# FFN loop: new homes for the value convolution and GELU output in the first pairs, and a reordered last trip and tail on the Activation engine

A Trainium2 kernel in raw Bass, reviewed for correctness before it was run.

## The reference

~~~python
import math
import jax, jax.numpy as jnp
from jax import lax
import numpy as np
D_MODEL = 1024
BATCH = 1
SEQ = 512
DEPTH = 1
DEC_BATCH = 8
DEC_SEQ = 8
PAST_LEN = 4096
PAGE_SIZE = 128
N_META = 16
D_LRU = 1024
LRU_BLOCKS = 16
LRU_BW = D_LRU // LRU_BLOCKS
LRU_CONV = 4
LRU_C = 8.0
ML_HEADS = 4
D_ML = 1024
ML_DH = D_ML // ML_HEADS
MLSTM_CHUNK = 64
D_FF = 2816
FFN_CONV = 3
N_IN = D_LRU + 4 * D_ML + 2 * ML_HEADS + 2 * D_MODEL
EPS = 1e-6
kernel_name = "hawk_mlstm_parallel_gated_convffn_step"
def rms_norm(x, g):
    xf = x.astype(jnp.float32)
    out = xf * lax.rsqrt(jnp.mean(xf * xf, axis=-1, keepdims=True) + EPS)
    return (out * g.astype(jnp.float32)).astype(x.dtype)
def causal_dwconv(u, buf, w, b):
    L = u.shape[1]
    W = w.shape[0]
    full = jnp.concatenate([buf.astype(u.dtype), u], axis=1)
    out = b + sum(full[:, j:j + L] * w[j] for j in range(W))
    return out, full[:, L:]
def rg_lru(x, h0, w_r, b_r, w_i, b_i, lam):
    B, L, C = x.shape
    xb = x.reshape(B, L, LRU_BLOCKS, LRU_BW)
    r = jax.nn.sigmoid(jnp.einsum('blnc,ncd->blnd', xb, w_r).reshape(B, L, C) + b_r)
    i = jax.nn.sigmoid(jnp.einsum('blnc,ncd->blnd', xb, w_i).reshape(B, L, C) + b_i)
    log_a = -LRU_C * r.astype(jnp.float32) * jax.nn.softplus(-lam.astype(jnp.float32))
    a = jnp.exp(log_a)
    inp = jnp.sqrt(-jnp.expm1(2.0 * log_a)) * (i * x).astype(jnp.float32)
    def step(h, t):
        a_t, u_t = t
        h = a_t * h + u_t
        return h, h
    h_last, hs = lax.scan(step, h0.astype(jnp.float32),
                          (jnp.swapaxes(a, 0, 1), jnp.swapaxes(inp, 0, 1)))
    return jnp.swapaxes(hs, 0, 1).astype(x.dtype), h_last
def mlstm_chunk(carry, inp):
    C, n, m = carry
    q, k, v, ig, lf = inp
    L = q.shape[2]
    b = jnp.cumsum(lf, axis=-1)
    causal = jnp.tril(jnp.ones((L, L), dtype=bool))
    dmat = jnp.where(causal, b[..., :, None] - b[..., None, :] + ig[..., None, :], -jnp.inf)
    inter = b + m[..., None]
    m_t = jnp.maximum(jnp.max(dmat, axis=-1), inter)
    w = jnp.exp(dmat - m_t[..., None])
    s = jnp.einsum('bhtd,bhsd->bhts', q, k) * w
    e_int = jnp.exp(inter - m_t)
    num = jnp.einsum('bhts,bhsv->bhtv', s, v) + e_int[..., None] * jnp.einsum('bhtd,bhdv->bhtv', q, C)
    den = jnp.sum(s, axis=-1) + e_int * jnp.einsum('bhtd,bhd->bht', q, n)
    h = num / jnp.maximum(jnp.abs(den), jnp.exp(-m_t))[..., None]
    bL = b[..., -1]
    g = bL[..., None] - b + ig
    m_new = jnp.maximum(bL + m, jnp.max(g, axis=-1))
    decay = jnp.exp(bL + m - m_new)
    wk = jnp.exp(g - m_new[..., None])
    C_new = decay[..., None, None] * C + jnp.einsum('bhs,bhsd,bhsv->bhdv', wk, k, v)
    n_new = decay[..., None] * n + jnp.einsum('bhs,bhsd->bhd', wk, k)
    return (C_new, n_new, m_new), h
def mlstm_seq(q, k, v, ig, lf, C, n, m, lead):
    B, H, Ltot, _ = q.shape
    carry = (C, n, m)
    outs = []
    if lead > 0:
        carry, h0 = mlstm_chunk(carry, (q[:, :, :lead], k[:, :, :lead], v[:, :, :lead],
                                        ig[:, :, :lead], lf[:, :, :lead]))
        outs.append(h0)
    T = Ltot - lead
    cs = math.gcd(T, MLSTM_CHUNK)
    nc = T // cs
    def to_chunks(a):
        a = a[:, :, lead:]
        a = a.reshape(a.shape[:2] + (nc, cs) + a.shape[3:])
        return jnp.moveaxis(a, 2, 0)
    carry, hs = lax.scan(mlstm_chunk, carry,
                         (to_chunks(q), to_chunks(k), to_chunks(v), to_chunks(ig), to_chunks(lf)))
    hs = jnp.moveaxis(hs, 0, 2).reshape(B, H, T, v.shape[-1])
    outs.append(hs)
    return jnp.concatenate(outs, axis=2), carry
def conv_ffn(xn, buf, w_up, cw, cb, w_down):
    up = xn @ w_up
    upc, new_buf = causal_dwconv(up, buf, cw, cb)
    val, gate = jnp.split(upc, 2, axis=-1)
    return (jax.nn.gelu(gate) * val) @ w_down, new_buf
def block(x, lead, st, lp):
    lru_conv_buf, lru_h, C, n, m, ffn_buf = st
    sdt = lru_h.dtype
    B, L, _ = x.shape
    xn = rms_norm(x, lp['norm1_g'])
    z = xn @ lp['w_in'] + lp['b_in']
    sizes = [D_LRU, D_ML, D_ML, D_ML, D_ML, ML_HEADS, ML_HEADS, D_MODEL]
    u, q, k, v, o, ipre, fpre, ga, gb = jnp.split(z, np.cumsum(sizes).tolist(), axis=-1)
    uc, new_lru_conv = causal_dwconv(u, lru_conv_buf, lp['lru_conv_w'], lp['lru_conv_b'])
    ha, new_lru_h = rg_lru(uc, lru_h, lp['lru_w_r'], lp['lru_b_r'], lp['lru_w_i'], lp['lru_b_i'], lp['lru_lambda'])
    def heads(a):
        return a.reshape(B, L, ML_HEADS, ML_DH).transpose(0, 2, 1, 3).astype(jnp.float32)
    qh = heads(q) * (ML_DH ** -0.5)
    kh = heads(k)
    vh = heads(v)
    ig = ipre.astype(jnp.float32).transpose(0, 2, 1)
    lf = jax.nn.log_sigmoid(fpre.astype(jnp.float32)).transpose(0, 2, 1)
    hb, (Cn, nn_, mn) = mlstm_seq(qh, kh, vh, ig, lf, C.astype(jnp.float32), n.astype(jnp.float32),
                                  m.astype(jnp.float32), lead)
    hb = hb.transpose(0, 2, 1, 3)
    hb = hb * lax.rsqrt(jnp.mean(hb * hb, axis=-1, keepdims=True) + EPS)
    hb = (hb.reshape(B, L, D_ML) * lp['mlstm_head_g'].astype(jnp.float32)).astype(x.dtype) * jax.nn.sigmoid(o)
    merged = jax.nn.sigmoid(ga) * (ha @ lp['w_branch_a']) + jax.nn.sigmoid(gb) * (hb @ lp['w_branch_b'])
    x = x + merged @ lp['w_out']
    f, new_ffn = conv_ffn(rms_norm(x, lp['norm2_g']), ffn_buf, lp['w_up'], lp['ffn_conv_w'],
                          lp['ffn_conv_b'], lp['w_down'])
    x = x + f
    return x, (new_lru_conv.astype(sdt), new_lru_h.astype(sdt), Cn.astype(sdt), nn_.astype(sdt),
               mn.astype(sdt), new_ffn.astype(sdt))
def setup_inputs(seed: int = 0) -> dict:
    key = jax.random.key(seed)
    ks = jax.random.split(key, 32)
    def nrm(k, shape, s):
        return jax.random.normal(k, shape, jnp.float32) * s
    f_off = D_LRU + 4 * D_ML + ML_HEADS
    b_in = nrm(ks[11], (DEPTH, N_IN), 0.01)
    b_in = b_in.at[:, f_off:f_off + ML_HEADS].add(jnp.linspace(3.0, 6.0, ML_HEADS))
    a0 = jax.random.uniform(ks[18], (DEPTH, D_LRU), jnp.float32, minval=0.9, maxval=0.999)
    s0 = a0 ** (1.0 / LRU_C)
    lru_lambda = jnp.log(s0) - jnp.log1p(-s0)
    return {
        "x_prompt": nrm(ks[0], (BATCH, SEQ, D_MODEL), 1.0),
        "x_sample": nrm(ks[1], (DEC_BATCH, DEC_SEQ, D_MODEL), 1.0),
        "state_lru_conv": nrm(ks[2], (DEPTH, DEC_BATCH, LRU_CONV - 1, D_LRU), 1.0),
        "state_lru_h": nrm(ks[3], (DEPTH, DEC_BATCH, D_LRU), 0.5),
        "state_mlstm_C": nrm(ks[4], (DEPTH, DEC_BATCH, ML_HEADS, ML_DH, ML_DH), 0.05),
        "state_mlstm_n": nrm(ks[5], (DEPTH, DEC_BATCH, ML_HEADS, ML_DH), 0.05),
        "state_mlstm_m": nrm(ks[6], (DEPTH, DEC_BATCH, ML_HEADS), 1.0),
        "state_ffn_conv": nrm(ks[7], (DEPTH, DEC_BATCH, FFN_CONV - 1, 2 * D_FF), 1.0),
        "meta_tokens": nrm(ks[8], (N_META, D_MODEL), 1.0),
        "norm1_g": 1.0 + nrm(ks[9], (DEPTH, D_MODEL), 0.02),
        "w_in": nrm(ks[10], (DEPTH, D_MODEL, N_IN), D_MODEL ** -0.5),
        "b_in": b_in,
        "lru_conv_w": nrm(ks[12], (DEPTH, LRU_CONV, D_LRU), LRU_CONV ** -0.5),
        "lru_conv_b": nrm(ks[13], (DEPTH, D_LRU), 0.01),
        "lru_w_r": nrm(ks[14], (DEPTH, LRU_BLOCKS, LRU_BW, LRU_BW), LRU_BW ** -0.5),
        "lru_b_r": nrm(ks[15], (DEPTH, D_LRU), 0.01),
        "lru_w_i": nrm(ks[16], (DEPTH, LRU_BLOCKS, LRU_BW, LRU_BW), LRU_BW ** -0.5),
        "lru_b_i": nrm(ks[17], (DEPTH, D_LRU), 0.01),
        "lru_lambda": lru_lambda,
        "mlstm_head_g": 1.0 + nrm(ks[19], (DEPTH, D_ML), 0.02),
        "w_branch_a": nrm(ks[20], (DEPTH, D_LRU, D_MODEL), D_LRU ** -0.5),
        "w_branch_b": nrm(ks[21], (DEPTH, D_ML, D_MODEL), D_ML ** -0.5),
        "w_out": nrm(ks[22], (DEPTH, D_MODEL, D_MODEL), D_MODEL ** -0.5),
        "norm2_g": 1.0 + nrm(ks[23], (DEPTH, D_MODEL), 0.02),
        "w_up": nrm(ks[24], (DEPTH, D_MODEL, 2 * D_FF), D_MODEL ** -0.5),
        "ffn_conv_w": nrm(ks[25], (DEPTH, FFN_CONV, 2 * D_FF), FFN_CONV ** -0.5),
        "ffn_conv_b": nrm(ks[26], (DEPTH, 2 * D_FF), 0.01),
        "w_down": nrm(ks[27], (DEPTH, D_FF, D_MODEL), D_FF ** -0.5),
        "final_g": 1.0 + nrm(ks[28], (D_MODEL,), 0.02),
    }
def reference(x_prompt, x_sample, state_lru_conv, state_lru_h, state_mlstm_C, state_mlstm_n,
              state_mlstm_m, state_ffn_conv, meta_tokens, norm1_g, w_in, b_in, lru_conv_w, lru_conv_b,
              lru_w_r, lru_b_r, lru_w_i, lru_b_i, lru_lambda, mlstm_head_g, w_branch_a, w_branch_b,
              w_out, norm2_g, w_up, ffn_conv_w, ffn_conv_b, w_down, final_g):
    dt = x_prompt.dtype
    bp = x_prompt.shape[0]
    meta = jnp.broadcast_to(meta_tokens[None].astype(dt), (bp, N_META, D_MODEL))
    xp = jnp.concatenate([meta, x_prompt], axis=1)
    xs = x_sample
    new_p = []
    new_s = []
    for l in range(DEPTH):
        lp = {
            'norm1_g': norm1_g[l], 'w_in': w_in[l], 'b_in': b_in[l],
            'lru_conv_w': lru_conv_w[l], 'lru_conv_b': lru_conv_b[l],
            'lru_w_r': lru_w_r[l], 'lru_b_r': lru_b_r[l], 'lru_w_i': lru_w_i[l], 'lru_b_i': lru_b_i[l],
            'lru_lambda': lru_lambda[l], 'mlstm_head_g': mlstm_head_g[l],
            'w_branch_a': w_branch_a[l], 'w_branch_b': w_branch_b[l], 'w_out': w_out[l],
            'norm2_g': norm2_g[l], 'w_up': w_up[l], 'ffn_conv_w': ffn_conv_w[l],
            'ffn_conv_b': ffn_conv_b[l], 'w_down': w_down[l],
        }
        zero = (jnp.zeros((bp, LRU_CONV - 1, D_LRU), dt), jnp.zeros((bp, D_LRU), dt),
                jnp.zeros((bp, ML_HEADS, ML_DH, ML_DH), dt), jnp.zeros((bp, ML_HEADS, ML_DH), dt),
                jnp.zeros((bp, ML_HEADS), dt), jnp.zeros((bp, FFN_CONV - 1, 2 * D_FF), dt))
        xp, sp = block(xp, N_META, zero, lp)
        xs, ss = block(xs, 0, (state_lru_conv[l], state_lru_h[l], state_mlstm_C[l], state_mlstm_n[l],
                               state_mlstm_m[l], state_ffn_conv[l]), lp)
        new_p.append(sp)
        new_s.append(ss)
    def stk(lst, i):
        return jnp.stack([t[i] for t in lst], axis=0)
    y_prompt = rms_norm(xp[:, N_META:], final_g)
    y_sample = rms_norm(xs, final_g)
    return (y_prompt, y_sample,
            stk(new_p, 0), stk(new_p, 1), stk(new_p, 2), stk(new_p, 3), stk(new_p, 4), stk(new_p, 5),
            stk(new_s, 0), stk(new_s, 1), stk(new_s, 2), stk(new_s, 3), stk(new_s, 4), stk(new_s, 5))
_drawn_inputs = setup_inputs
def setup_inputs(seed=0):
    import zlib
    import numpy as np
    out = dict(_drawn_inputs(seed))
    spreads = {}
    factors = {'state_mlstm_n': 3.005,
     'lru_b_r': 23.396,
     'lru_b_i': 8.0,
     'mlstm_head_g': 8.0,
     'norm2_g': 2.866,
     'ffn_conv_b': 7.805,
     'final_g': 7.474}
    for name, (base, spread) in spreads.items():
        noise = np.random.default_rng([zlib.crc32(name.encode()), seed]).standard_normal(out[name].shape)
        drawn = base * np.exp(spread * noise) if base else spread * noise
        out[name] = __import__('jax').numpy.asarray(drawn.astype(out[name].dtype))
    for name, factor in factors.items():
        out[name] = (out[name] * factor).astype(out[name].dtype)
    return out
~~~

## The kernel before

This version passed the check below.

Parts that the change does not touch are left out, as marked.

~~~python
import numpy as np
import concourse.bass as bass
from concourse import mybir
from contextlib import ExitStack
F32 = mybir.dt.float32
F32R = mybir.dt.float32r
ALU = mybir.AluOpType
ACT = mybir.ActivationFunctionType
AX = mybir.AxisListType
ds = bass.ds
D = 1024
P = 128
KT = D // P
SEQ, META = 512, 16
TP = SEQ + META
NB, LS = 8, 8
T = TP + NB * LS
M0 = META - 2
HALF = M0 + 2 * P
BEGIN = 512 - HALF
HALF_D = T // 2
TD = T - META
TT = -(-T // P)
LAST = T - (TT - 1) * P
TAIL = LAST - NB * LS
NS = NB + 1
HEADS, DH = 4, 256
LW, FW = 4, 3
FF = 2816
UPT = 2 * FF // P
HK = FF // P // 2
BW = 64
EPS = 1e-6
LRU_C = 8.0
LSE_TERMS = 8
LSE_MID = 3
NEG = -1.0e30
D_MAX = 1.0e22
COL_I = D + 4 * D
COL_F = COL_I + HEADS
COL_GA = COL_F + HEADS
COL_GB = COL_GA + D
C_N1, C_N2, C_BIN, C_BGA, C_BGB, C_CW, C_CB, C_BR, C_BI = 0, 8, 16, 56, 64, 72, 104, 112, 120
C_LAM, C_HG, C_H0 = 128, 136, 144
C_NS, C_FCB, C_FG = 256, 320, 364
C_FCW = (384, 384 + UPT, 512)
C_LC = (640, 768)
C_FC = 896
NROW = 15
COL_GROUPS = ((0, 8), (8, NROW))
ROWS = [128, 80, 116, 88, 44, 96, 96] + [88] * 8
B_GATE, B_U, B_GA, B_HEAD0, B_WA = 0, 1, 9, 17, 25
B_HEAD = B_WA
B_GB = B_HEAD + 8 * HEADS
B_WB = B_GB + 8
B_OUT = B_WB + 8
B_FFN = B_OUT + 8
T_COLS = 0
T_XN = 1
XN = 16
T_COLS2 = T_XN + XN
T_U = T_COLS2 + 2
T_GA = T_U + 8
T_HEAD0 = T_GA + 8
RAW = 2
SPLIT = 2 * P
GATE_W = 32 + HEADS
# ... lines 68 to 70 left out
PARTS = (1, 2, 0, 3)
TILES, T_NEXT = {}, T_HEAD0
for h_ in range(-1, HEADS):
# ... lines 74 to 77 left out
    if h_ < 0:
        T_WA = T_NEXT
        T_NEXT += 8
LRU_TURN = (4, 6, 9, 11, 13, 15, 17, 19)
LRU_EXP = (5, 7, 10, 12, 14, 16, 18, 20)
LRU_ROOT = (6, 8, 12, 14, 16, 18, 21, 21)
LRU_SPLIT = (7, 9, 13, 15, 17, 19, 22, 23)
LRU_SWAP = (0, 6, 7, 9, 12, 14, 16, 18)
U0 = LW - 1
US = U0 + TP
UGR = LW - 1 + LS
UW = US + UGR * NB
UN = UW - (LW - 1)
UH = UN // 2
# ... lines 92 to 97 left out
TW = TT * P
PAIR = 2 * LS
VW = DH + 1
VE = DH + 2
SPILL = (2, 6, 7)
# ... lines 103 to 110 left out
ORDER = (0, 2, 4, 6, 1, 3, 5, 7)
NKW, NZ = TT + 2, TT + NB
C_SLOTS = NB
# ... lines 114 to 116 left out
T_WB = T_NEXT
T_OUT = T_WB + 8
T_FFN = T_OUT + 8
FC_SET = P // 18
FC = -(-UPT // FC_SET)
TB = 4 * T
SLOT = 4 * HK * P
WS = P + 16
LINE = 256
SHIFT = 192
UP0 = FW - 1
US0 = UP0 + SEQ
UG = FW - 1 + LS
UW_F = US0 + UG * NS
CV_N = SEQ + UG * NB
NPAIR = UPT // 2
QK = KT // 2
QN = QK * P
QT = (TD + 2) // 2 + 1
QS = T - QT - M0
UH_F = SEQ + UP0 - QS
GROUP, LAG, GROUPS = 4, 5, 6
RING = 7
# ... lines 140 to 169 left out
PIECES = tuple(weight_order())
UNIT = {key: n for n, key in enumerate(PIECES)}
DOWN = tuple(key for key in PIECES if key[0] == "D")
DOWN_AT = {key: n for n, key in enumerate(DOWN)}
QUARTER = {"B11": 0, "B21": 1, "T1": 2, "B22": 3, "T3": 4}
X_FIRST = {"B11": 1, "T3": 2}
X_LATER = {"T1": 1, "B21": 2, "T2": 3, "B22": 4, "T4": 5}
def x_count(op, k):
    return 2 * k + X_FIRST[op] if op in X_FIRST else 2 * QK + 5 * k + X_LATER[op]
FINAL = 8 * (GROUPS - 2)
PE_ONCE = {name: n + 1 for n, name in enumerate(("rms_turned", "gate_psum", "gate_summed", "lc_done", "gt_done", "n_turned", "ssum_done", "fc_done"))}
ACT_ONCE = {name: n + 1 for n, name in enumerate(("rms_copied", "lam_exp", "gate_copied", "gate_evicted", "gate_exp", "lc_ready", "guard_ready", "n_ready", "frms", "fc_evicted"))}
# ... lines 182 to 187 left out
SPLIT_AT = {key: n + 1 for n, key in enumerate(key for key in PIECES if not split_by_dve(*key))}
# ... lines 189 to 205 left out
def weight_sum_order():
# ... lines 207 to 210 left out
    for i in range(NPAIR + 1):
# ... lines 212 to 215 left out
        if i + 1 < NPAIR:
            yield "T1", i + 1
        if i + 1 < NPAIR:
            yield "T2", i + 1
def copy_order():
    for i in range(NPAIR + 1):
        if i < NPAIR:
            yield "P1", i
        if i < NPAIR:
            yield "P5", i
        if i < NPAIR:
            yield "P2", i
def tap_order():
    for i in range(NPAIR + 1):
        if i:
            yield "gate", i - 1
# ... lines 232 to 235 left out
ADDED = numbered(key for key in sum_order() if key[0] != "C21")
SCALED = numbered(sum_order())
READY = numbered(key for key in sum_order() if key[0] in ("C21", "C22"))
WEIGHT_SUM = numbered(weight_sum_order())
COPIED = numbered(copy_order())
TAPPED = numbered(tap_order())
class Chain:
# ... lines 243 to 253 left out
    def loop(self, first, last, per, body):
# ... lines 255 to 260 left out
        self.base, self.n = 0, start + per * (last - first)
def grouped(ap, g):
    return ap.rearrange("p (b l) -> p b l", l=g)
def windows(ap):
    return bass.AP(ap.tensor, ap.offset, [ap.ap[0], [PAIR, 4], [1, 2 * PAIR]])
def late_pairs(ap):
    return grouped(ap, 2 * PAIR)[:, :, PAIR:2 * PAIR]
N0 = TP + PAIR
def flat(ap):
    return ap.rearrange("p o t -> p (o t)")
def hybrid_layer(nc, a, o):
    w_in, b_in = a["w_in"][0], a["b_in"][0]
    ctx = ExitStack()
    with ctx:
# ... lines 275 to 277 left out
        def sem(name):
            return ctx.enter_context(nc.semaphore(name))
# ... lines 280 to 284 left out
        SB_HEAD = 6 * TB + 10272 + 640
# ... lines 286 to 304 left out
        SB = SB_HEAD
# ... lines 306 to 374 left out
        rrow = sb("rms_row", [P, T], o_h + 81632)
        flast = sb("f_last", [P, UPT, 18], o_h + 81632)
        xfour = sb("x_four", [P, QT], o_h + 81632 + TB)
        rbc = sb("rstd", [P, T - M0], o_p + 512 * NROW + 1024 + 1024 + 8 * TW + 1312 - 1024)
# ... lines 379 to 385 left out
        r = f_ring * (RING - 4)
        up = sb("up", [P, 2, UW_F], r)
        r += 8 * UW_F
        s_one, s_two, s_five = sb("sum_one", [P, QT], r), sb("sum_two", [P, QT], r + 1184), sb("part_five", [P, QT], r + 2 * 1184)
        r += 3 * 1184
        val_taps = sb("val_taps", [P, CV_N + 4], r)
        r += 4 * CV_N + 32
        later_sum = {op: sb(f"weight_sum_{op}", [P, QN], r + 4 * QN * n) for n, op in enumerate(("T2", "T4"))}
        r += 8 * QN + 1760
# ... lines 395 to 426 left out
        FIN = META + TW
# ... lines 428 to 458 left out
        adram = nc.dram_tensor("decay_rows", [HEADS, TW], F32, kind="Internal").ap()
        xdram = nc.dram_tensor("x_turned", [P, 8 * T], F32, kind="Internal").ap()
        rdram = nc.dram_tensor("rms_rows", [TW], F32, kind="Internal").ap()
        hdram = nc.dram_tensor("head_rows", [DH, TW], F32, kind="Internal").ap()
        kdram, vdram = (nc.dram_tensor(n_, [TW, DH], F32, kind="Internal").ap() for n_ in ("key_rows", "value_rows"))
        mdram = nc.dram_tensor("merged_rows", [P, SPILL[2] - SPILL[0], T - M0], F32, kind="Internal").ap()
        ydram = nc.dram_tensor("out_rows", [TD, D], F32, kind="Internal").ap()
        edram = nc.dram_tensor("inter_rows", [HEADS, T], F32, kind="Internal").ap()
        ring = ctx.enter_context(nc.psum_tensor("ring", [P, 2, 2, 512], F32))
        bank = ctx.enter_context(nc.psum_tensor("bank", [P, 4, 512], F32))
        wide = [ring[:, s].rearrange("p h t -> p (h t)") for s in range(2)]
        def X(n):
            return bank[:, n % 2, 272:272 + P]
# ... lines 472 to 475 left out
        ZP = bank[:, 2:4, 0:VE]
        by = bank[:, 2]
        def bank2(s):
            return bank[:, 2 * s:2 * s + 2].rearrange("p h t -> p (h t)")
        xsq, xdiff = bank2(0)[:, 0:T - M0], bank[:, 3, 0:QT]
        def of(z, t0=0, t1=T):
            return z[:, BEGIN + t0:BEGIN + t1]
        def of_down(z, t0, t1=T):
            return z[:, 512 - HALF_D + t0:512 - HALF_D + t1]
        def of_first(z, t0=0, t1=T):
            return z[:, SPLIT + t0:SPLIT + t1]
        def ring_bank(n):
            return ring[:, n % 4 // 2, n % 2]
        def turned(n):
            if n < 8:
                return ring_bank(n // 2)[:, SPLIT * (n % 2):SPLIT * (n % 2) + SPLIT]
            return ring_bank(n)[:, 0:T - SPLIT]
        def first_z(g):
            return bank2(g)[:, SPLIT - BEGIN:] if g < RAW else wide[(T_U + g) % 2]
        def halves(m0):
            return (m0, HALF), (HALF, T)
        pool_ = bank[:, :, :].rearrange("p h t -> p (h t)")
        cv = (val_taps[:, 0:CV_N], pool_[:, 0:CV_N])
        sample_product = pool_[:, CV_N:CV_N + TD - SEQ]
        acc_a = (bank[:, 2, 0:QT], bank[:, 3, 0:QT])
        acc_b, acc_c = ring[:, 0, 0, 0:QT], ring[:, 0, 1, 0:QT]
        def acc(i, op):
            return {"B21": acc_b, "T1": acc_c, "B22": acc_c}[op] if op in ("B21", "T1", "B22") else acc_a[i % 2]
        def down_out(g, m):
            if g < GROUPS - 2:
                return wide[1]
            return (wide[1], wide[0], bank2(1), wide[1], wide[0], bank2(1), wide[0], wide[1])[m]
        late_ring = wide
        def final(i):
            return bank[:, i, 0:2 * P] if i < 4 else late_ring[1][:, 0:2 * P]
        fsum = late_ring[0][:, 0:2], late_ring[0][:, 512:512 + TT - 2]
        CUT = META + 2 * P
        w_loaded = [sem("w_loaded0"), sem("w_loaded1")]
        piece_split_dve = sem("piece_split_dve")
        pair_loaded = [sem("pair_loaded0"), sem("pair_loaded1")]
        w_hi, w_lo, piece_rounded, piece_split = sem("w_hi"), sem("w_lo"), sem("piece_rounded"), sem("piece_split")
        tile_done, tile_evicted = sem("tile_done"), sem("tile_evicted")
        x_in = [sem(f"x_in{i}") for i in range(TT)]
        rows_in = [sem("rows_in0"), sem("rows_in1")]
        gate_rows_in, x2_in = sem("gate_in"), sem("x2_in")
# ... lines 521 to 556 left out
        up_ready, tap_done = sem("up_ready"), sem("tap_done")
        gate_conv, gelu_done, prod_done, g_hi, g_lo = (
            sem("gate_conv"), sem("gelu_done"), sem("prod_done"), sem("g_hi"), sem("g_lo"))
        fin_sq, fin_acc, fin_gain, fin_first, fin_last, fin_sum, fin_root, fin_rms, fin_turned = (
            sem("fin_sq"), sem("fin_acc"), sem("fin_gain"), sem("fin_first"), sem("fin_last"), sem("fin_sum"),
# ... lines 562 to 575 left out
        def _(sp):
# ... lines 577 to 591 left out
            def load_tile(dst, sems, i):
# ... lines 593 to 597 left out
                else:
                    sp.dma_start(dst[0:TAIL, i], xp[SEQ - TAIL:SEQ]).then_inc(sems[i], 16)
                    sp.dma_start(dst[TAIL:LAST, i], xs).then_inc(sems[i], 16)
            for i in range(2):
# ... lines 602 to 621 left out
            params(rows_in[1], ((1, 0, aview(a["lru_lambda"][0])), (1, 8, aview(a["mlstm_head_g"][0])),
# ... lines 623 to 628 left out
                    (6, 0, a["state_lru_conv"][0, 4:8].rearrange("b j (f c) -> (b j f) c", c=P))))
            sp.dma_start(rows[0:2 * UPT, 7:7 + NB],
                         a["state_ffn_conv"][0].rearrange("b j (f c) -> (j f) b c", c=P)).then_inc(rows_in[1], 16)
            sp.wait_ge(w_lo, 2)
# ... lines 633 to 758 left out
            def load_heads(h):
# ... lines 760 to 762 left out
                for j in range(2):
                    sp.dma_start(grouped(hb[:, 2 * h + j, N0:T], PAIR), late_pairs(rows_[:, j, N0:TW])).then_inc(ht_in, 16)
            for h in range(HEADS):
                for n in range(2 if h else 3, 8):
# ... lines 767 to 886 left out
            sp.dma_start(y[:, 0:TT - 1, 0:6 * P], ydram[0:SEQ, 0:6 * P].rearrange("(i p) d -> p i d", p=P)
                         ).then_inc(y_in, 16)
            sp.dma_start(y[0:TD - SEQ, TT - 1, 0:6 * P], ydram[SEQ:TD, 0:6 * P]).then_inc(y_in, 16)
            for j in range(FC_SET):
                fc_store(j)
            yp, ys = o["y_prompt"][0], o["y_sample"].rearrange("b l d -> (b l) d")
            for i in range(TT):
# ... lines 894 to 897 left out
                else:
                    sp.dma_start(ys, y[0:TD - SEQ, i]).then_inc(y_out, 16)
            for s, n in ((lru_out, 4), (m_out, 2), (cp_out, 4), (n_out, 2), (f_out, 2 * FC_SET),
                         (y_out, TT)):
# ... lines 902 to 976 left out
        def _(act):
# ... lines 978 to 1119 left out
            def evict_u(g):
# ... lines 1121 to 1123 left out
                act.wait_ge(tile_done, t + 1)
                st(act.activation(u[:, g, U0:US], of(z, 0, TP), ACT.Identity, bias=bias))
                act.wait_ge(tile_evicted, t)
                act.activation(u[:, g, US:UW].rearrange("p (b l) -> p b l", l=UGR)[:, :, LW - 1:],
                               of(z, TP).rearrange("p (b l) -> p b l", l=LS), ACT.Identity, bias=bias
                               ).then_inc(tile_evicted, 1)
            def main_hi(g):
# ... lines 1131 to 1135 left out
            def project(n):
                h, part, j = n // 8, PARTS[n % 8 // 2], n % 2
                t, s = TILES["proj", h, n % 8], h % 2
                z = wide[proj_slot(h, n % 8)]
                if h == HEADS:
                    jj = n - 8 * HEADS
# ... lines 1142 to 1151 left out
                if part in (1, 2):
                    act.wait_ge(tile_evicted, t)
                    act.wait_ge(tile_done, t + 1)
                    st(act.activation(dst[:, j, 0:T], of(z), ACT.Identity, bias=bias))
                    st.wait()
                    act.activation(late_pairs(dst[:, j, N0:TW]), grouped(of(z, N0), PAIR),
                                   ACT.Identity, bias=bias).then_inc(tile_evicted, 1)
                elif part == 0:
                    evict(t, dst[:, j, M0:], of(z, M0), ACT.Identity, scale=1.0 / 16, bias=qb[:, 2 * h + j:2 * h + j + 1])
                else:
                    evict(t, dst[:, j, M0:], of(z, M0), ACT.Sigmoid, bias=bias)
# ... lines 1163 to 1171 left out
            def gate_evict():
                act.wait_ge(gate_rows_in, 48)
                act.wait_ge(pe_once, PE_ONCE["gate_summed"])
                st(act.activation(by_halves(gs[:, 0, :]), bank[0:HEADS, 2:4, 0:T // 2], ACT.Identity, bias=gbias[:, 0:1]))
                act.activation(by_halves(gs[:, 1, :]), bank[32:32 + HEADS, 2:4, 0:T // 2], ACT.Copy
                               ).then_inc(act_once, 1)
# ... lines 1178 to 1185 left out
            for g in range(RAW, 31):
# ... lines 1187 to 1194 left out
                elif g < 16:
                    f = g - 8
                    if f == 0:
                        act.wait_ge(x_spill, 16)
                    evict(t, merged[:, f, M0:], of(wide[t % 2], M0), ACT.Sigmoid, bias=cols[:, C_BGA + f:C_BGA + f + 1])
                elif g < 24:
                    project(g - 16)
# ... lines 1202 to 1345 left out
            act.wait_ge(pe_once, PE_ONCE["ssum_done"])
            act.activation(rbc[:, :], of(wide[1], M0), ACT.Sqrt, scale=1.0 / D, bias=eps).then_inc(act_once, 1)
            hist = cols[:, C_FC:C_FC + P * NB].rearrange("p (b c) -> p b c", c=P)
            def history(i, j):
                ft = i + UPT // 2 * j
                if i:
                    act.wait_ge(gate_conv if j else val_conv, i)
                act.activation(grouped(up[:, j, US0:UW_F - UG], UG)[:, :, 0:FW - 1], hist[:, :, ft:ft + UPT + 1:UPT], ACT.Copy
                               ).then_inc(hist_done, 1)
            def part_five(i):
                act.wait_ge(tile_done, unit_done("T1", i))
                if i:
                    act.wait_ge(sum_added, ADDED["C22", i - 1])
                act.activation(s_five[:, :], acc(i, "T1"), ACT.Copy).then_inc(part_copied, 1)
            def part_two(i):
                act.wait_ge(tile_done, unit_done("T2", i))
                if i:
                    act.wait_ge(sum_added, ADDED["C12", i - 1])
                act.activation(s_two[:, 0:QS], acc(i, "T2")[:, 0:QS], ACT.Copy).then_inc(part_copied, 1)
            def first_tap(i, j):
                ft = i + UPT // 2 * j
                act.wait_ge(up_ready, READY["C22" if j else "C21", i])
                act.wait_ge(sum_scaled, SCALED["C12" if j else "C11", i])
                act.wait_ge(hist_done, 2 * i + 2)
                if i:
                    act.wait_ge(g_lo if j else prod_done, i)
                act.activation(cv[j], up[:, j, 0:CV_N], ACT.Identity,
                               scale=cols[:, C_FCW[0] + ft:C_FCW[0] + ft + 1], bias=cols[:, C_FCB + ft:C_FCB + ft + 1]
                               ).then_inc(tap_done, 1)
            def gelu(i):
                act.wait_ge(gate_conv, i + 1)
                act.activation(cv[1], cv[1], ACT.Gelu_apprx_tanh).then_inc(gelu_done, 1)
            def product_hi(i):
                g, k_ = divmod(i, GROUP)
                act.wait_ge(prod_done, i + 1)
                if g >= 2:
                    act.wait_ge(tile_done, unit_done("D", g - 2, 7))
                act.activation(gh[g % 2][:, k_, 0:SEQ], cv[1][:, 0:SEQ], ACT.Copy).then_inc(g_hi, 1)
                act.activation(gh[g % 2][:, k_, SEQ:], sample_product, ACT.Copy).then_inc(g_hi, 1)
            history(0, 0)
            history(0, 1)
            for i in range(NPAIR):
                d = down_at(i)
                if i:
                    part_one(i)
                if i:
                    first_tap(i - 1, 1)
                ahead("B11", i)
                if i:
                    gelu(i - 1)
                if d:
                    ahead("D", *d)
                if i:
                    ahead("T4", i - 1)
                part_five(i)
                if i:
                    first_tap(i - 1, 0)
                part_two(i)
                ahead("T1", i)
                ahead("B21", i)
                if i == NPAIR - 1:
                    product_hi(i - 1)
                ahead("T2", i)
                if 0 < i < NPAIR - 1:
                    product_hi(i - 1)
                ahead("B22", i)
                if d:
                    ahead("D", d[0], d[1] + 1)
                ahead("T3", i)
                if i:
                    history(i, 0)
                    history(i, 1)
            def square(m):
                act.wait_ge(tile_evicted, down_out_count(FINAL + m + 1))
                if m >= 3:
                    act.wait_ge(fin_acc, m - 2)
                act.activation((facc if m == 0 else fsq[1 + m % 2])[:, META:T], resid[:, m, META:], ACT.Square
                               ).then_inc(fin_sq, 1)
                act.wait_ge(fin_sq, m + 1)
                act.activation(resid[:, m, META:], resid[:, m, META:], ACT.Copy,
                               scale=cols[:, C_FG + m:C_FG + m + 1]).then_inc(fin_gain, 1)
            i, g0, g1 = NPAIR - 1, GROUPS - 2, GROUPS - 1
            first_tap(i, 1)
            ahead("D", g0, 0)
            gelu(i)
            ahead("T4", i)
            first_tap(i, 0)
            ahead("D", g0, 1)
            ahead("D", g0, 2)
            product_hi(i)
            ahead("D", g1, 0)
            ahead("D", g1, 1)
            square(0)
            ahead("D", g1, 2)
            square(1)
            ahead("D", g0, 3)
            square(2)
            ahead("D", g1, 3)
            ahead("D", g0, 4)
            square(3)
            full = UPT // FC_SET
            rest = 18 * (UPT - FC_SET * full)
            act.wait_ge(pe_once, PE_ONCE["fc_done"])
            st(act.activation(flat(fout[:, 0:full]), bank2(0)[0:18 * FC_SET, 0:P * full], ACT.Copy))
            st.wait()
            act.activation(fout[0:rest, full], bank2(0)[0:rest, P * full:P * full + P], ACT.Copy
                           ).then_inc(act_once, 1)
            for m in range(4, 7):
                square(m)
            act.activation(misc[:, 205:206], eps, ACT.Sqrt)
            act.wait_ge(fin_acc, 5)
# ... lines 1457 to 1464 left out
            for i in range(TT):
                n = P if i < TT - 1 else TD - SEQ
                if i == 2:
                    root(1)
# ... lines 1469 to 1472 left out
        def _(dve):
# ... lines 1474 to 1552 left out
            def lru_rates():
                L_ = cols[:, C_LAM:C_LAM + 8]
                mul_add(lam[0], L_, -1.0, L_, ALU.mult, ALU.max).then_inc(rates, 1)
            def lru_rates_rest():
                L_ = cols[:, C_LAM:C_LAM + 8]
# ... lines 1558 to 1634 left out
            def gates_rows():
# ... lines 1636 to 1639 left out
                st(cpy(gq[0:HEADS, 0:N0], A[:, 0:N0]))
                st(cpy(late_pairs(gq[0:HEADS, N0:TW]), grouped(A[:, N0:T], PAIR)))
                st(tt(gq[32:32 + HEADS, 0:N0], ig[:, 0:N0], Bc[:, 0:N0], ALU.subtract))
                st(tt(late_pairs(gq[32:32 + HEADS, N0:TW]), grouped(ig[:, N0:T], PAIR), grouped(Bc[:, N0:T], PAIR),
                      ALU.subtract))
                st(cpy(gq[96:96 + HEADS, 0:N0], M[:, 0:N0]))
                st(cpy(late_pairs(gq[96:96 + HEADS, N0:TW]), grouped(M[:, N0:T], PAIR)))
            def gates_inter():
                A, M = yy, s4
# ... lines 1649 to 1661 left out
            def evict_wa(f):
                t = T_WA + f
                dve.wait_ge(tile_done, t + 1)
                dve.wait_ge(tile_evicted, t)
                tt(merged[:, f, M0:], of(wide[t % 2], M0), merged[:, f, M0:], ALU.mult).then_inc(tile_evicted, 1)
            lru_rates()
            conv(0)
# ... lines 1669 to 1746 left out
            for h in range(HEADS):
# ... lines 1748 to 1783 left out
                for c in range(TT):
# ... lines 1785 to 1895 left out
                    for j in range(2):
# ... lines 1897 to 1901 left out
                        st.wait()
                        mul_add(grouped(hb[:, f, N0:T], PAIR), late_pairs(bank2(j)[:, N0:TW]), gcol,
                                grouped(so[s][:, j, N0:T], PAIR), ALU.mult, ALU.mult).then_inc(head_done, 1)
            for f in range(2, 8):
                hb_rest(f)
# ... lines 1907 to 1910 left out
            def wb_pair(i):
                for j in range(2):
# ... lines 1913 to 1915 left out
                    dve.wait_ge(tile_evicted, t)
                    tt(flat(g_), of(wide[(T_WB + j) % 2], M0), flat(g_), ALU.mult).then_inc(tile_evicted, 1)
                    dve.wait_ge(tile_evicted, t + 1)
                    tt(flat(m_), flat(m_), flat(g_), ALU.add).then_inc(m_done, 1)
# ... lines 1920 to 1970 left out
            for f in range(8):
# ... lines 1972 to 1974 left out
                dve.wait_ge(tile_done, t + 1)
                tt(resid[:, f, M0:], of(wide[t % 2], M0), resid[:, f, M0:], ALU.add).then_inc(tile_evicted, 1)
                dve.wait_ge(tile_evicted, t + 1)
                if f < QK:
# ... lines 1979 to 2026 left out
            def sample_rows(U):
                return grouped(U[:, US0:UW_F - UG], UG)
            def last_rows(i, j):
                st.wait()
                cpy(flast[:, i + UPT // 2 * j].rearrange("p (b l) -> p b l", l=2),
                    grouped(up[:, j, US0 - 2:UW_F - 2], UG)[:, :, 0:2]).then_inc(up_ready, 1)
            def sum_one_one(i):
                b = acc(i, "B21")[:, 0:QS]
# ... lines 2035 to 2038 left out
                if i:
                    dve.wait_ge(val_conv, i)
                tt(up[:, 0, 0:QS], b, rbc[:, 0:QS], ALU.mult).then_inc(sum_scaled, 1)
            def sum_one_two(i):
                c = acc(i, "B22")[:, 0:QS]
# ... lines 2044 to 2047 left out
                if i:
                    dve.wait_ge(gate_conv, i)
                tt(up[:, 1, 0:QS], c, rbc[:, 0:QS], ALU.mult).then_inc(sum_scaled, 1)
            def second_half(i, j, z):
                st(tt(up[:, j, QS:US0], z[:, 0:UH_F], rtwo[:, 0:UH_F], ALU.mult))
                ins = tt(sample_rows(up[:, j])[:, :, FW - 1:], grouped(z[:, UH_F:QT], LS), grouped(rtwo[:, UH_F:QT], LS),
                         ALU.mult)
                ins.then_inc(sum_scaled, 1)
                dve.wait_ge(sum_scaled, SCALED["C22" if j else "C21", i])
                last_rows(i, j)
            def sum_two_two(i):
                b = acc(i, "B21")
                dve.wait_ge(part_copied, COPIED["P5", i])
                dve.wait_ge(tile_done, unit_done("T3", i))
                dve.wait_ge(sum_scaled, SCALED["C11", i])
                tt(b, s_five[:, :], acc(i, "T3"), ALU.add).then_inc(sum_added, 1)
                dve.wait_ge(sum_added, ADDED["C22", i])
                second_half(i, 1, b)
            def two_one(i):
                dve.wait_ge(tile_done, unit_done("T4", i))
                second_half(i, 0, acc(i, "T4"))
            def other_taps(i, j):
                ft, U, c_ = i + UPT // 2 * j, up[:, j], cv[j]
                w = [cols[:, C_FCW[m] + ft:C_FCW[m] + ft + 1] for m in range(FW)]
                dve.wait_ge(tap_done, TAPPED["gate" if j else "value", i])
                st.link(mul_add(c_, U[:, 1:1 + CV_N], w[1], c_))
                mul_add(c_, U[:, 2:2 + CV_N], w[2], c_).then_inc(gate_conv if j else val_conv, 1)
            def sample_conv(c_):
                return bass.AP(c_.tensor, c_.offset + US0, [c_.ap[0], [UG, NB], [1, LS]])
            def product(i):
                dve.wait_ge(gelu_done, i + 1)
                dve.wait_ge(val_conv, i + 1)
                st(tt(grouped(sample_product, LS), sample_conv(val_taps[:, :]), sample_conv(cv[1]), ALU.mult))
                st.wait()
                tt(cv[1][:, 0:SEQ], cv[0][:, 0:SEQ], cv[1][:, 0:SEQ], ALU.mult).then_inc(prod_done, 1)
            def product_lo(i):
                g, k_ = divmod(i, GROUP)
                dve.wait_ge(g_hi, 2 * i + 1)
                st(tt(gl[g % 2][:, k_, 0:SEQ], cv[1][:, 0:SEQ], gh[g % 2][:, k_, 0:SEQ].bitcast(F32), ALU.subtract))
                st.wait()
                dve.wait_ge(g_hi, 2 * i + 2)
                tt(gl[g % 2][:, k_, SEQ:], sample_product, gh[g % 2][:, k_, SEQ:].bitcast(F32), ALU.subtract).then_inc(g_lo, 1)
            def down_evict(g, m):
                dve.wait_ge(tile_done, unit_done("D", g, m))
                tt(resid[:, m, META:], of_down(down_out(g, m), META), resid[:, m, META:], ALU.add).then_inc(tile_evicted, 1)
            for i in range(NPAIR):
                d = down_at(i)
                if i:
                    sum_two_two(i - 1)
                    weight_sum_four(i)
                if split_by_dve("B22", i):
                    weight_low("B22", i)
                if i:
                    other_taps(i - 1, 1)
                if i + 1 < NPAIR:
                    weight_sums(i + 1)
                if split_by_dve("T3", i):
# ... lines 2105 to 2107 left out
                if i:
                    two_one(i - 1)
                if i + 1 < NPAIR:
                    weight_sum_two(i + 1)
                if i:
# ... lines 2113 to 2121 left out
                sum_one_one(i)
            i = NPAIR
            sum_two_two(i - 1)
            other_taps(i - 1, 1)
# ... lines 2126 to 2160 left out
            for i in range(TT):
                n = P if i < TT - 1 else TD - SEQ
                if i == 2:
                    inverse(1)
# ... lines 2165 to 2167 left out
        def _(pe):
# ... lines 2169 to 2182 left out
            def gemm(b, t, bslot, tslot, kn, xh_, xl_, wait_k=None, m0=M0):
                pe.wait_ge(w_lo, b + 1)
                begin(t)
                split_product(wide[tslot], bslot, kn, xh_, xl_, wait_k, m0=m0).then_inc(tile_done, 1)
            pe.wait_ge(const_done, 2)
            pe.wait_ge(n1_in, 16)
# ... lines 2189 to 2193 left out
            def row_transposes(t, m0, m1):
                for m in range(m0, m1):
                    last = pe.transpose(wide[t % 2][:, P * (m - m0):P * (m - m0) + ROWS[m]],
                                        rows[0:ROWS[m], m, :], ident[0:ROWS[m], 0:ROWS[m]])
                last.then_inc(tile_done, 1)
# ... lines 2199 to 2284 left out
            for kk in range(KT):
                last = split_product(wide[(T_U + RAW) % 2], None, KT, xh, xl, ks=[kk], weight=(whi3[:, :], wlo3[:, :]))
                if kk == 4:
                    gate_products()
            last.then_inc(tile_done, 1)
            def lru_gates(p):
# ... lines 2291 to 2305 left out
                A, B = slice(0, BW), slice(BW, P)
                for hf in range(2):
                    c_ = slice(UH * hf, UH * hf + UH)
                    for g, k_, m_ in ((0, A, A), (0, B, B), (1, A, B), (1, B, A)):
                        x_ = us[p % 2][k_, c_] if g else uc[k_, p, c_]
                        last = pe.matmul(bank[m_, 2 * g + hf, 0:UH], bd[g][k_, p, m_], x_, start=True, stop=True,
                                         tile_position=(k_.start, m_.start), skip_group_check=True)
# ... lines 2313 to 2319 left out
            def fill(h, n, ks=range(KT)):
# ... lines 2321 to 2327 left out
                m0 = 0 if h < HEADS and PARTS[n // 2] in (1, 2) else M0
                last = split_product(wide[proj_slot(h, n)], b % 2, KT, xh, xl, ks=ks, m0=m0)
                if ks[-1] == KT - 1:
                    last.then_inc(tile_done, 1)
# ... lines 2332 to 2357 left out
            for h in range(HEADS):
# ... lines 2359 to 2373 left out
                def values(c):
# ... lines 2375 to 2402 left out
                    def outer():
# ... lines 2404 to 2409 left out
                        if c < 4:
                            pe.wait_ge(head_lo, lows(h, "keys", c))
                            for ii in range(2):
                                c_ = slice(P * ii, P * ii + P)
                                lz = three(ZP[:, ii], kh[kappa % 3][:, c_], kl[:, c_], vh[:, c, :], vl[s][:, c, :], True, True)
                            lz.then_inc(z_done, 1)
                            return
# ... lines 2417 to 2514 left out
            def down_product(g, m):
                n, z, kn = UNIT["D", g, m], down_out(g, m), group_size(g)
                w, l = fhi[n % RING], flo[n % RING]
                pe.wait_ge(piece_split, split_done("D", g, m))
                first, last_ = g < GROUPS - 1, g != GROUPS - 2
                for kk in range(kn):
                    pe.wait_ge(g_lo, GROUP * g + kk + 1)
                    for o_, (w_, x_) in enumerate(((w, gh[g % 2]), (w, gl[g % 2]), (l, gh[g % 2]))):
                        for t0, t1 in ((META, HALF_D), (HALF_D, T)):
                            last = pe.matmul(of_down(z, t0, t1), w_[:, kk * WS:kk * WS + P], x_[:, kk, t0 - META:t1 - META],
                                             start=first and kk == 0 and o_ == 0, stop=last_ and kk == kn - 1 and o_ == 2,
                                             skip_group_check=True)
                last.then_inc(tile_done, 1)
            for i in range(NPAIR):
                d = down_at(i)
                if i >= 2:
                    pe.wait_ge(sum_scaled, SCALED["C21", i - 2])
                up_product("B11", i, True)
                if d:
                    if d == (0, 0):
                        pe.wait_ge(act_once, ACT_ONCE["frms"])
                    else:
                        pe.wait_ge(tile_evicted, down_out_count(8 * d[0] + d[1]))
                    down_product(*d)
                if i:
                    pe.wait_ge(sum_added, ADDED["C22", i - 1])
                    up_product("T4", i - 1, False)
                if i:
                    pe.wait_ge(sum_scaled, SCALED["C12", i - 1])
                else:
                    pe.wait_ge(tile_evicted, T_OUT + 8)
                up_product("T1", i, True)
                if i:
                    pe.wait_ge(sum_scaled, SCALED["C11", i - 1])
                    pe.wait_ge(sum_scaled, SCALED["C22", i - 1])
                else:
                    pe.wait_ge(tile_evicted, T_OUT + 8)
                up_product("B21", i, True)
                if i == 0:
                    pe.wait_ge(sq_added, 8)
                    for t0, t1 in halves(M0):
                        last = pe.matmul(of(wide[1], t0, t1), ones[:, :], rbc[:, t0 - M0:t1 - M0], start=True, stop=True)
                    last.then_inc(pe_once, 1)
                pe.wait_ge(part_copied, COPIED["P1", i])
# ... lines 2559 to 2565 left out
                up_product("T3", i, False)
            i, g0, g1 = NPAIR - 1, GROUPS - 2, GROUPS - 1
            pe.wait_ge(tile_evicted, down_out_count(FINAL))
            down_product(g0, 0)
# ... lines 2570 to 2578 left out
            for m in range(3, 8):
# ... lines 2580 to 2582 left out
                if m == 3:
                    pe.wait_ge(tile_evicted, down_out_count(FINAL + 3))
                    for n in range(FC):
                        ft, w_ = FC_SET * n, 18 * min(FC_SET, UPT - FC_SET * n)
                        last = pe.transpose(bank2(0)[0:w_, P * n:P * n + P],
                                            flast[:, ft:ft + w_ // 18].rearrange("p f r -> p (f r)"), ident[:, :])
                    last.then_inc(pe_once, 1)
            def sums(buf, tiles, start=True, stop=True):
# ... lines 2591 to 2595 left out
            def turn_out(i, f):
                n = P if i < TT - 1 else TD - SEQ
                t0 = META + P * i
                x_ = f7[:, t0:t0 + n] if f == 7 else resid[:, f, t0:t0 + n]
# ... lines 2600 to 2620 left out
_INS = ["x_prompt", "x_sample", "state_lru_conv", "state_lru_h", "state_mlstm_C", "state_mlstm_n",
# ... lines 2622 to 2624 left out
_OUTS = [("y_prompt", (1, SEQ, D)), ("y_sample", (NB, LS, D)),
# ... lines 2626 to 2629 left out
def kernel(**inputs):
# ... lines 2631 to 2634 left out
    for name in _INS:
        x = np.ascontiguousarray(inputs[name])
        arrays[f"in_{name}"] = x
        a[name] = nc.dram_tensor(f"in_{name}", x.shape, mybir.dt.from_np(x.dtype), kind="ExternalInput").ap()
    for name, shape in _OUTS:
        o[name] = nc.dram_tensor(f"out_{name}", shape, F32, kind="ExternalOutput").ap()
# ... lines 2641 to 2644 left out
~~~

## The change

While no down projection is running, the PSUM pair `wide[1]` is idle. The first `LAG - 1` pairs therefore accumulate the value convolution there and write the GELU output to the SBUF buffer that used to hold the value taps. From pair 4 on, the old placement returns, and the first down product waits until the last product has read `wide[1]`. In the final pair, the history copy, the taps, the GELU and the high-part rounding move ahead of weight-splitting work, so that the last down products can start sooner.

~~~diff
--- before.py
+++ after.py
@@ -495,8 +495,12 @@
         def halves(m0):
             return (m0, HALF), (HALF, T)
         pool_ = bank[:, :, :].rearrange("p h t -> p (h t)")
         cv = (val_taps[:, 0:CV_N], pool_[:, 0:CV_N])
+        def value_conv(i):
+            return wide[1][:, 0:CV_N] if i < LAG - 1 else cv[0]
+        def gelu_out(i):
+            return cv[0] if i < LAG - 1 else cv[1]
         sample_product = pool_[:, CV_N:CV_N + TD - SEQ]
         acc_a = (bank[:, 2, 0:QT], bank[:, 3, 0:QT])
         acc_b, acc_c = ring[:, 0, 0, 0:QT], ring[:, 0, 1, 0:QT]
         def acc(i, op):
@@ -1368,14 +1372,14 @@
                 act.wait_ge(sum_scaled, SCALED["C12" if j else "C11", i])
                 act.wait_ge(hist_done, 2 * i + 2)
                 if i:
                     act.wait_ge(g_lo if j else prod_done, i)
-                act.activation(cv[j], up[:, j, 0:CV_N], ACT.Identity,
+                act.activation(cv[1] if j else value_conv(i), up[:, j, 0:CV_N], ACT.Identity,
                                scale=cols[:, C_FCW[0] + ft:C_FCW[0] + ft + 1], bias=cols[:, C_FCB + ft:C_FCB + ft + 1]
                                ).then_inc(tap_done, 1)
             def gelu(i):
                 act.wait_ge(gate_conv, i + 1)
-                act.activation(cv[1], cv[1], ACT.Gelu_apprx_tanh).then_inc(gelu_done, 1)
+                act.activation(gelu_out(i), cv[1], ACT.Gelu_apprx_tanh).then_inc(gelu_done, 1)
             def product_hi(i):
                 g, k_ = divmod(i, GROUP)
                 act.wait_ge(prod_done, i + 1)
                 if g >= 2:
@@ -1407,13 +1411,17 @@
                     product_hi(i - 1)
                 ahead("T2", i)
                 if 0 < i < NPAIR - 1:
                     product_hi(i - 1)
+                if i == NPAIR - 1:
+                    history(i, 0)
+                    history(i, 1)
+                    first_tap(i, 1)
                 ahead("B22", i)
                 if d:
                     ahead("D", d[0], d[1] + 1)
                 ahead("T3", i)
-                if i:
+                if 0 < i < NPAIR - 1:
                     history(i, 0)
                     history(i, 1)
             def square(m):
                 act.wait_ge(tile_evicted, down_out_count(FINAL + m + 1))
@@ -1424,16 +1432,15 @@
                 act.wait_ge(fin_sq, m + 1)
                 act.activation(resid[:, m, META:], resid[:, m, META:], ACT.Copy,
                                scale=cols[:, C_FG + m:C_FG + m + 1]).then_inc(fin_gain, 1)
             i, g0, g1 = NPAIR - 1, GROUPS - 2, GROUPS - 1
-            first_tap(i, 1)
+            gelu(i)
+            first_tap(i, 0)
             ahead("D", g0, 0)
-            gelu(i)
             ahead("T4", i)
-            first_tap(i, 0)
+            product_hi(i)
             ahead("D", g0, 1)
             ahead("D", g0, 2)
-            product_hi(i)
             ahead("D", g1, 0)
             ahead("D", g1, 1)
             square(0)
             ahead("D", g1, 2)
@@ -2066,9 +2073,9 @@
             def two_one(i):
                 dve.wait_ge(tile_done, unit_done("T4", i))
                 second_half(i, 0, acc(i, "T4"))
             def other_taps(i, j):
-                ft, U, c_ = i + UPT // 2 * j, up[:, j], cv[j]
+                ft, U, c_ = i + UPT // 2 * j, up[:, j], cv[1] if j else value_conv(i)
                 w = [cols[:, C_FCW[m] + ft:C_FCW[m] + ft + 1] for m in range(FW)]
                 dve.wait_ge(tap_done, TAPPED["gate" if j else "value", i])
                 st.link(mul_add(c_, U[:, 1:1 + CV_N], w[1], c_))
                 mul_add(c_, U[:, 2:2 + CV_N], w[2], c_).then_inc(gate_conv if j else val_conv, 1)
@@ -2076,11 +2083,11 @@
                 return bass.AP(c_.tensor, c_.offset + US0, [c_.ap[0], [UG, NB], [1, LS]])
             def product(i):
                 dve.wait_ge(gelu_done, i + 1)
                 dve.wait_ge(val_conv, i + 1)
-                st(tt(grouped(sample_product, LS), sample_conv(val_taps[:, :]), sample_conv(cv[1]), ALU.mult))
+                st(tt(grouped(sample_product, LS), sample_conv(value_conv(i)), sample_conv(gelu_out(i)), ALU.mult))
                 st.wait()
-                tt(cv[1][:, 0:SEQ], cv[0][:, 0:SEQ], cv[1][:, 0:SEQ], ALU.mult).then_inc(prod_done, 1)
+                tt(cv[1][:, 0:SEQ], value_conv(i)[:, 0:SEQ], gelu_out(i)[:, 0:SEQ], ALU.mult).then_inc(prod_done, 1)
             def product_lo(i):
                 g, k_ = divmod(i, GROUP)
                 dve.wait_ge(g_hi, 2 * i + 1)
                 st(tt(gl[g % 2][:, k_, 0:SEQ], cv[1][:, 0:SEQ], gh[g % 2][:, k_, 0:SEQ].bitcast(F32), ALU.subtract))
@@ -2532,8 +2539,9 @@
                 up_product("B11", i, True)
                 if d:
                     if d == (0, 0):
                         pe.wait_ge(act_once, ACT_ONCE["frms"])
+                        pe.wait_ge(prod_done, LAG - 1)
                     else:
                         pe.wait_ge(tile_evicted, down_out_count(8 * d[0] + d[1]))
                     down_product(*d)
                 if i:
~~~

## The check

The check is the build for the chip, then a run in the instruction-level simulator with its race detector on. The run must end, and the outputs must be finite and agree with the reference within bounds. The ways it can end:

A. it passes
B. a data race: two accesses to the same memory (SBUF, PSUM or DRAM) that nothing orders, a PSUM bank conflict among them
C. a semaphore race: a wait that different increments can meet, or an increment or clear that is not ordered with a wait and can change what the wait sees
D. deadlock or hang: instructions wait on each other for ever, whether the build finds the cycle, the simulator stops, or the run times out
E. NaN or inf turns up in an output or on the way
F. wrong values: finite, but they differ from the reference by more than the check allows
G. a read of memory that was never written or still holds another tile's data, or an access out of bounds
H. the build refuses the kernel: no space, an operand or instruction that the hardware rules do not allow, or a check of the builder such as low-precision accumulation
I. the chip stops the program with an error

## The review, before the run

Constants used: `CV_N` = 592, `US0` = 514, `NPAIR` = 22, `LAG` = 5, `GROUP` = 4, `GROUPS` = 6, `RING` = 7.

**`wide[1]` as value accumulator, pairs 0 to 3.** This is the riskiest reuse.
- In the FFN loop, `acc` places products in `bank` 2 and 3 and in `ring[:, 0]`. `ring[:, 1]` holds only the sum-of-squares product of trip 0, then the down outputs.
- ACT reads the sum of squares through `Sqrt` before the loop. `first_tap(0, 0)` comes later on ACT and waits for `up_ready`, which follows DVE work that uses the normaliser.
- From pair to pair, `first_tap(i, 0)` waits for `prod_done >= i`, so `product(i-1)` has read the old values.
- The handover to PE is `pe.wait_ge(prod_done, LAG - 1)`. Products 0 to 3 give exactly 4, and pair 4 already uses SBUF.
- That wait closes no cycle. `down_product(0, 0)` already needs `g_lo >= 4`, and product 3 needs only work from trip 4.
- The down product opens with `start=True` in both banks, so DVE or ACT data left there cannot be added in.

**`cv[0]` as GELU output, pairs 0 to 3.**
- `gelu(i)` overwrites what `product(i-1)` read. ACT has already passed `product_hi(i-1)`, which waits for `prod_done >= i`.
- At the switch, `first_tap(4, 0)` waits for `prod_done >= 4`, so `product(3)` has read GELU output 3.
- `val_taps` is now first written by `gelu(0)`, slightly earlier than before. That is still after `part_five(0)` and `part_two(0)`, hence after the T_OUT evictions that gate T1 and B21. The earlier tenant of that address is not shown, so a small doubt remains.

**`cv[1]`.** `product(i)` writes it after `gelu_done`. `first_tap(i+1, 1)` waits for `g_lo >= i+1`, after both the high and low readers.

**Operands.**
- Each product reads one PSUM and one SBUF tensor in either placement. Per the Trainium skill's page "PSUM — Partial Sum Buffer", one VectorE instruction may take only one PSUM tensor input.
- All writes are fp32. A 592-column access across two banks was already used for `cv[1]`.
- `sample_conv` ends at 514 + 70 + 7 = 591, inside 592. Its base follows `c_.offset`, so the `ring` view is addressed correctly.

**Last trip and tail.** A deadlock is the next concern.
- The last `ahead` is `("D", g0, 4)`, with seven pieces after it. This points to `ahead(X)` splitting the piece seven units after X.
- `first_tap(21, 1)` now precedes `ahead("B22", 21)`. It needs C22 of pair 21, hence T3(21) on PE. That piece lies two units after T2(21), so it is already split.
- The DVE work before C22 needs ACT's `first_tap(20, ·)`, `gelu(20)`, `product_hi(20)` and the part copies. All of these come earlier in trip 21.
- `first_tap(21, 0)` needs T4(21), which follows `down_product(g0, 0)` on PE. Both pieces are within seven units of T3(21).
- `product_hi(21)` needs `prod_done` 22, which needs no piece split by the delayed calls. Those calls supply pieces from D(g1,1) onward. D(g1,0) itself waits for `g_lo` 22.
- The place deserving least trust is the unseen DVE tail. If it split one of those late pieces before `product(21)`, the new order could deadlock. The visible DVE splits are B22 and T3 only.

**Counts.**
- `history` still runs once per pair and half, giving 44 for `hist_done >= 2*21+2`. The condition `0 < i < NPAIR - 1` removes the duplicate.
- Tap order stays gate 20, value 20, gate 21, value 21, matching `TAPPED`.
- `history(21, ·)` waits for both convolutions of pair 20. It writes columns disjoint from the DVE sums and from the columns `last_rows` reads.
- No semaphore gains a second incrementing engine. PE's new wait is on a semaphore only DVE raises.

**Numerics.** The arithmetic and its order per element are unchanged. Only the storage moves, all of it fp32.

Chances: A 87%, B 4%, C 1%, D 4%, E 0.5%, F 1.5%, G 1%, H 0.5%, I 0.5%.

Forecast: A

## The result

The version passed the check. It also gave the right result on a Trainium2 chip.

## Which parts matter

Each of these was run through the same check:

- the change without its part at lines 1372 to 1377 (from `act.activation(cv[j], up[:, j, 0:CV_N], ACT.Identity,`) of the kernel before: gave wrong values ("output 0 (1, 512, 1024): relative error 1.030e+00 (under 2e-2 is asked for); farthest at (0, 385, 992): 17.63743782043457 for -34.711395263671875 / output 1 (8, 8, 1024): relative error 1.349e+00 (under 2e-2 is asked for); farthest at (7, 0, 462): 17.238630294799805 for -24.932374954223633 / output 2 (1, 1, 3, 1024): relative error 2.894e-06 (under 2e-2 is asked for); farthest at (0, 0, 1, 98): -3.766167640686035 for -3.766185998916626")
- the change without its part at lines 2080 to 2536 (from `st(tt(grouped(sample_product, LS), sample_conv(val_taps[:, :]), sample`) of the kernel before: failed with a data race ("PsumBankConflict: PSUM bank conflict (core 0): PE WRITE(ring) and the earlier DVE WRITE(ring) both use PSUM bank 2, partitions 0-31, and nothing orders them: the earlier instruction is DVE instruction #754 and engine PE is only synchronized with DVE instructions through #751. Two engines may not access one 2048-byte PSUM bank within the same 32-partition quadrant at the same time, reads included and whether or not their bytes overlap (here partitions 0-127 on DVE and 0-127 on PE): the bank is one single-ported RAM per partition and the hardware does not ")

## Why

**PE handover of `wide[1]`.** For pairs 0 to 3, DVE accumulates the value taps in `wide[1]`, which is also where `down_out` puts the first down product.
- `pe.wait_ge(prod_done, LAG - 1)` orders the two. `product(3)` waits for `val_conv` 4, which the last tap writer raises, and its own increment brings `prod_done` to 4.
- The older wait inside `down_product` is `pe.wait_ge(g_lo, GROUP * g + kk + 1)`. At `kk = 0` it asks only for 1, so the first matmul could start while later pairs still used the buffer.
- The run without lines 2080 to 2536 failed with "PE WRITE(ring) and the earlier DVE WRITE(ring) both use PSUM bank 2". That part holds the product's operands as well as the wait. The reported access is a DVE write, however, and the product writes only `sample_product` and `cv[1]`, both in `bank`. The missing wait is therefore the natural cause.

**The count must be neither lower nor higher.**
- A count of 3 would leave pair 3 unordered (not run).
- A count of 5 could hang, if the first down product runs in trip 5. In code order PE puts `down_product(*d)` before `up_product("T4", i - 1, False)`. `product(4)` needs T4 of pair 4, so PE would wait for work it issues later (not run).

**All four users must agree on the home.** `first_tap`, `gelu`, `other_taps` and `product` take the value and GELU buffers from `value_conv(i)` and `gelu_out(i)`; the gate convolution stays in `cv[1]`.
- The run without lines 1372 to 1377 left `first_tap` and `gelu` on the old buffers. DVE then added its taps to whatever `wide[1]` held, and the product read first taps where it expected the GELU.
- Outputs 0 and 1 came back with relative errors 1.030 and 1.349, although only four of 22 pairs were affected. Output 2, the LRU convolution state, stayed at 2.894e-06.

**Why GELU moves too.** `cv[1]` is PSUM. With the value convolution also in PSUM, leaving the GELU there would give one VectorE instruction two PSUM tensor inputs. The Trainium skill's page "PSUM — Partial Sum Buffer" says the second then reads as zeros. Writing the GELU to `cv[0]` in SBUF leaves one input of each kind. This slip was not run alone.

**Reuse between pairs.** `act.wait_ge(g_lo if j else prod_done, i)` keeps the next first tap behind the previous readers. The same wait covers the switch at pair 4, when `val_taps` turns from GELU output back into accumulator. `gelu(i)` follows `product_hi(i-1)` on ACT, which waited for `prod_done`.

**Last trip.** `history` and `first_tap(21, 1)` precede `ahead("B22", 21)`. `0 < i < NPAIR - 1` drops the later copy, so `hist_done` still ends at 44. The tap order is unchanged.

**Not settled.** The tail order was never run by itself; the runs show that the whole change passes with it, not that it is necessary. `ahead`, `down_at`, the DVE tail and the earlier tenant of `val_taps` lie in left-out lines; the pass covers them without explaining them. No timing is shown, so any gain in speed is open.

## On a chip

The version also gave the right result on a Trainium2 chip, so correctness is not left to the simulator alone. The Trainium skill's page "PSUM — Partial Sum Buffer" says colliding accesses raise an error and can corrupt data. A clean run does not try every engine timing; the ordering rests on the semaphore waits in the code. Nothing shown measures speed.

## The review in hindsight

The forecast was right. The step that decided it was matching `prod_done >= LAG - 1` to products 0 to 3 and checking that pair 4 already uses SBUF. It also checked that each product mixes one PSUM input with one SBUF input.

One statement was loose: "`down_product(0, 0)` already needs `g_lo >= 4`". The wait sits inside the `kk` loop and starts at 1, and only the last step needs 4. The argument that there is no cycle survives, because the whole product does need 4. The wording hides how much the new wait does, and the run without that part showed it with a bank conflict.

The deadlock check of the tail rested on a guess about `ahead` from its visible calls. The review said that the unseen DVE tail deserved least trust, and the pass closed that doubt.

## What to carry to other kernels

When an idle PSUM bank is lent to another engine, find the first instruction of the bank's next owner and read which count it really waits for. A wait inside a loop may admit the first step long before the last one.
When a buffer's home depends on the trip, check that every writer and reader uses the same choice; leaving two users on the old buffers spoiled both main outputs.
Before moving an operand to PSUM, check that no VectorE instruction ends up with two PSUM tensor inputs.
